# A change to a kernel

A Trainium2 kernel in raw Bass. Each change is traced through the code before it is run; then its result is given, and at the end why.

## The inputs

From the reference program:

~~~python
D_MODEL = 1024
BATCH = 1
SEQ = 256
DEPTH = 2
CTX_LEN = 256
GRID_W = 64
N_HEADS = 8
QK_NOPE = 64
QK_ROPE = 32
QK_HEAD = QK_NOPE + QK_ROPE
V_HEAD = 64
Q_LORA = 384
KV_LORA = 256
KV_IN = KV_LORA + QK_ROPE
ROPE_AXIS_DIM = QK_ROPE // 2
ROPE_THETA = 10000.0
Q_BLOCK = 128
POOL_WINDOWS = (2, 4, 8, 16)
POOL_GROUPS = 4
POOL_GROUP = 128
POOL_WIDTH = POOL_GROUPS * POOL_GROUP
AB_IN = Q_LORA + KV_IN + POOL_WIDTH
MIX_OUT = N_HEADS * V_HEAD + POOL_WIDTH
D_CONV = 1024
CONV_WIDTH = 3
PEER_HEADS = 8
PEER_N_KEYS = 128
PEER_TOPK = 16
PEER_D_KEY = 128
PEER_N_EXPERTS = PEER_N_KEYS * PEER_N_KEYS
PEER_CHUNK = 128
EPS = 1e-6
N_EVEN = (DEPTH + 1) // 2
N_ODD = DEPTH // 2
kernel_name = 'hybrid_mla_pool_shortconv_peer'
_drawn_inputs = setup_inputs
def setup_inputs(seed: int = 0) -> dict:
    key = jax.random.key(seed)
    ks = jax.random.split(key, 26)
    D = D_MODEL
    def nrm(k, shape, std):
        return std * jax.random.normal(k, shape, jnp.float32)
    return {
        'x': nrm(ks[0], (BATCH, SEQ, D), 1.0),
        'c': nrm(ks[1], (BATCH, D), 1.0),
        'ctx': nrm(ks[2], (BATCH, CTX_LEN, D), 1.0),
        'c_ctx': nrm(ks[3], (D,), 1.0),
        'mod_w': nrm(ks[4], (DEPTH, D, 6 * D), 0.5 * D ** -0.5),
        'mod_b': nrm(ks[5], (DEPTH, 6 * D), 0.02),
        'norm_mix': 1.0 + nrm(ks[6], (DEPTH, D), 0.02),
        'norm_ffn': 1.0 + nrm(ks[7], (DEPTH, D), 0.02),
        'ab_w_in': nrm(ks[8], (N_EVEN, D, AB_IN), D ** -0.5),
        'q_a_norm': 1.0 + nrm(ks[9], (N_EVEN, Q_LORA), 0.02),
        'q_b_w': nrm(ks[10], (N_EVEN, Q_LORA, N_HEADS * QK_HEAD), Q_LORA ** -0.5),
        'kv_a_norm': 1.0 + nrm(ks[11], (N_EVEN, KV_LORA), 0.02),
        'kv_b_w': nrm(ks[12], (N_EVEN, KV_LORA, N_HEADS * (QK_NOPE + V_HEAD)), KV_LORA ** -0.5),
        'q_norm': 1.0 + nrm(ks[13], (N_EVEN, QK_HEAD), 0.02),
        'k_norm': 1.0 + nrm(ks[14], (N_EVEN, QK_HEAD), 0.02),
        'pool_w': nrm(ks[15], (N_EVEN, POOL_GROUPS, POOL_GROUP, POOL_GROUP), POOL_GROUP ** -0.5),
        'pool_scale': 1.0 + nrm(ks[16], (N_EVEN, POOL_WIDTH), 0.1),
        'ab_w_out': nrm(ks[17], (N_EVEN, MIX_OUT, D), MIX_OUT ** -0.5),
        'c_w_in': nrm(ks[18], (N_ODD, D, 3 * D_CONV), D ** -0.5),
        'c_conv': nrm(ks[19], (N_ODD, CONV_WIDTH, D_CONV), CONV_WIDTH ** -0.5),
        'c_w_out': nrm(ks[20], (N_ODD, D_CONV, D), D_CONV ** -0.5),
        'peer_wq': nrm(ks[21], (DEPTH, D, PEER_HEADS * PEER_D_KEY), D ** -0.5),
        'peer_keys': nrm(ks[22], (DEPTH, PEER_HEADS, 2, PEER_N_KEYS, PEER_D_KEY // 2), (PEER_D_KEY // 2) ** -0.5),
        'peer_u': nrm(ks[23], (DEPTH, PEER_N_EXPERTS, D), D ** -0.5),
        'peer_v': nrm(ks[24], (DEPTH, PEER_N_EXPERTS, D), 1.0),
    }
def setup_inputs(seed=0):
    import zlib
    import numpy as np
    out = dict(_drawn_inputs(seed))
    spreads = {}
    factors = {'q_a_norm': 7.132, 'kv_a_norm': 4.494, 'q_norm': 8.0, 'k_norm': 6.998}
    for name, (base, spread) in spreads.items():
        noise = np.random.default_rng([zlib.crc32(name.encode()), seed]).standard_normal(out[name].shape)
        drawn = base * np.exp(spread * noise) if base else spread * noise
        out[name] = __import__('jax').numpy.asarray(drawn.astype(out[name].dtype))
    for name, factor in factors.items():
        out[name] = (out[name] * factor).astype(out[name].dtype)
    return out
~~~

## The kernel

This version passes the check below. Parts that the changes do not touch are left out, as marked.

~~~python
from contextlib import ExitStack
import numpy as np
import concourse.bass as bass
from concourse import mybir
F32 = mybir.dt.float32
F32R = mybir.dt.float32r
U32 = mybir.dt.uint32
ALU = mybir.AluOpType
ACT = mybir.ActivationFunctionType
AX = mybir.AxisListType
P = 128
D = 1024
NC = D // P
T = 256
TT = T // P
HEADS = 8
NOPE, ROPE, VH = 64, 32, 64
QH = NOPE + ROPE
Q_LORA, KV_LORA = 384, 256
QC, KVC = Q_LORA // P, KV_LORA // P
GROUPS = 4
WINDOWS = (2, 4, 8, 16)
PAD = 8
KEYS = 128
TOPK = 16
PICKS = HEADS * TOPK
EPS = 1e-6
HROWS = 3 * HEADS
LAYERS = 2
MODS = 6
ROWS = MODS * NC
SLOTS = 3
MSLOTS = 4
NEG = -3.0e38
STREAM = [("win", 9), ("wout", NC), ("wq0", HEADS), ("u0", KEYS), ("v0", KEYS),
          ("cin", 3 * NC), ("cout", NC), ("wq1", HEADS), ("u1", KEYS), ("v1", KEYS)]
TILE0, LINE0 = {}, {}
_n = _m = 0
for _name, _count in STREAM:
    TILE0[_name], LINE0[_name] = _n, _m
    _n += _count
    _m += _count if _name[0] != "v" else 0
COUNT = dict(STREAM)
TILES = _n
OUTS = [("ctx", KVC), ("rope", 2), ("qb", HEADS), ("kb", HEADS), ("vb", 4), ("poolw", GROUPS)]
OUT0, _n = {}, 0
for _name, _count in OUTS:
    OUT0[_name] = _n
    _n += _count
SECOND_SCORES, EXPS, SAFE, TURN, TURNED = 30, (30, 66), 96, 84, 90
TOPK_AT, PICKS_AT = (0, 38), (24, 62)
UNROLLED = 78
class Chain:
    def __init__(self, eng, sem):
        self.eng, self.sem, self.n, self.at = eng, sem, 0, None
    def value(self):
        return self.n if self.at is None else self.at + self.n
    def inc(self, ins):
        ins.then_inc(self.sem, 1)
        self.n += 1
    def wait(self):
        self.eng.wait_ge(self.sem, self.value())
    def __call__(self, ins):
        self.inc(ins)
        self.wait()
    def enter(self, i, per):
        self.start, self.per, self.at = self.n, per, i * per
    def leave(self, times):
        assert self.n - self.start == self.per
        self.n, self.at = self.start + times * self.per, None
NORM_BANK = (7, 5, 7, 6, 3, 3, 3)
NORM_CHUNKS = (NC, NC, QC, KVC, NC, NC, NC)
def norms_at(k):
    return [(0, 0, 0), (0, 0, 1), (0, 3, 0), (1, 0, 0), (1, 3, 0)][k]
def hybrid_kernel(nc, xT, ctxT, c_row, c_cols, mod_first, mod_t, mod_b, norms, win_t, wrope, qa_g, kva_g, q_g, k_g, qb_w, kvb_w, pool_w,
# ... lines 76 to 78 left out
    with ExitStack() as ctx:
        def sb(name, shape, dt=F32):
            return ctx.enter_context(nc.sbuf_tensor(name, shape, dt))
        class Sems(dict):
            def __missing__(self, name):
                self[name] = ctx.enter_context(nc.semaphore(name))
                return self[name]
        S = Sems()
        PS = ctx.enter_context(nc.psum_tensor("PS", [P, 8, 512], F32))
        W = [sb(f"W{i}", [P, D]) for i in range(SLOTS)]
        WH = [sb(f"WH{i}", [P, D], F32R) for i in range(SLOTS)]
        WL = [sb(f"WL{i}", [P, D], F32R) for i in range(SLOTS)]
# ... lines 91 to 93 left out
        ch_ = sb("ch", [P, 2, T], F32R)
        cl_ = sb("cl", [P, 2, T], F32R)
        big = sb("big", [P, KEYS * T])
        C = big[:].rearrange("p (k t) -> p k t", t=T)
        oh1 = sb("oh1", [P, 4, 4, KEYS])
        oh2 = sb("oh2", [P, 4, 4, KEYS])
        M = [o[:, 2 * j:2 * j + 2].rearrange("p a b c -> p (a b c)") for o in (oh1, oh2) for j in range(2)]
        at = [0]
        def scratch(n, shape_str=None, dt=None, **kw):
            a = big[:, at[0]:at[0] + n]
            at[0] += n
            assert at[0] <= KEYS * T, at[0]
            if dt is not None:
                a = a.bitcast(dt)
            return a.rearrange(shape_str, **kw) if shape_str else a
# ... lines 109 to 140 left out
        at[0] = conv_at
        conv_u = scratch(2 * (T + 2), "p (b t) -> p b t", b=2)
        conv_s = scratch(T)
        conv_h = scratch(2 * 3 * T, "p (b k t) -> p b k t", b=2, k=3)
        at[0] = KEYS * T - 7680
        first_taken = at[0] // T
        picks = scratch(TT * 3 * PICKS, "p (t k n) -> p t k n", t=TT, k=3)
        sel_v = scratch(2 * TOPK, "p (a k) -> p a k", a=2)
        sel_f = scratch(2 * PICKS, "p (a h k) -> p a h k", a=2, h=HEADS)
# ... lines 150 to 152 left out
        top = scratch(PICKS, "p (h k) -> p h k", h=HEADS)
        pos = scratch(PICKS, dt=U32)
        dig = scratch(2 * PICKS, "p (a n) -> p a n", U32, a=2)
        eq = scratch(PICKS * TOPK, "p (n j) -> p n j", j=TOPK)
        keys = scratch(HEADS * KEYS, "p (h k) -> p h k", h=HEADS)
        q = scratch(HEADS * T, "p (h t) -> p h t", t=T)
        rinv = sb("rinv", [P, T])
        small = sb("small", [P, 64])
        eps = sb("eps", [P, 1])
        ones = sb("ones", [P, P])
        zero = sb("zero", [P, P])
        ident = sb("ident", [P, P])
        iota = sb("iota", [P, P])
# ... lines 166 to 180 left out
        picksT = sb("picksT", [P, 3, T])
        second = sb("second", [P, 2, 4])
# ... lines 183 to 185 left out
        def _(e):
            def weights(name, j, i=None, per=6):
                n = TILE0[name] + j
                if i is None:
                    if n >= SLOTS:
                        e.wait_ge(S["low_ready"], n - SLOTS + 1)
                    s = src[name][j:j + 1]
                else:
                    e.wait_ge(S["low_ready"], per * i + n - SLOTS + 1)
                    s = src[name][bass.ds(per * i + j, 1)]
                e.dma_start(W[n % SLOTS][:], s.rearrange("a p n -> (a p) n")).then_inc(S[f"landed{n % SLOTS}"], 16)
            def rows_tile(m, i=None):
                if i is not None or m >= MSLOTS:
                    e.wait_ge(S["rows_used"], m - MSLOTS + 1 + (0 if i is None else 12 * i))
                s = (mod_first if m < 2 * NC else mod_t)[m:m + 1] if i is None else mod_t[bass.ds(12 * i + m, 1)]
                e.dma_start(M[m % MSLOTS], s.rearrange("a p n -> (a p) n")).then_inc(S[f"rows_landed{m % MSLOTS}"], 16)
# ... lines 202 to 232 left out
            for layer in range(LAYERS):
# ... lines 234 to 246 left out
                if layer == 0:
                    e.wait_ge(S["g_ready"], 4 + T // 4)
                    with e.Fori(0, 4) as i:
                        for j in range(24):
# ... lines 251 to 271 left out
        def _(e):
            nc.gpsimd.memset(ones[:], 1.0).then_inc(S["const"], 1)
            nc.gpsimd.memset(zero[:], 0.0).then_inc(S["const"], 1)
            nc.gpsimd.memset(eps[:], EPS).then_inc(S["const"], 1)
            nc.gpsimd.iota(iota[:], [[1, P]], base=0, channel_multiplier=0,
                           allow_small_or_imprecise_dtypes=True).then_inc(S["const"], 1)
            e.wait_ge(S["const"], 4)
            ch = Chain(e, S["pool_chain"])
            for layer in range(LAYERS):
                e.wait_ge(S["picksT"], 6 * (layer + 1))
                with e.Fori(0, T // 16) as i:
                    ch.enter(i, 2)
                    for b in (1, 3):
                        e.wait_ge(S["g_ready"], 4 * i + layer * (T // 4) + b + 1)
                        ch.inc(nc.gpsimd.tensor_copy(second[:, b // 2, :], picksT[:, 1, bass.ds(16 * i + 4 * b, 4)]))
                        ch.wait()
                        e.sem_inc(S["pool_turn"], 1)
                        for j in range(4):
                            ins = nc.gpsimd.tensor_scalar(oh2[:, b, j, :], iota[:], second[:, b // 2, j:j + 1], None,
                                                          ALU.is_equal)
                        ins.then_inc(S["oh_pool"], 1)
                    ch.leave(T // 16)
        @block.tensor
        def _(e):
            mm = nc.tensor.matmul
            def linear(name, j, i=None, per=6):
                n, line, up = TILE0[name] + j, LINE0[name] + j, 0 if i is None else per * i
                e.wait_ge(S["low_ready"], up + n + 1)
                if line >= 2 or i is not None:
                    e.wait_ge(S["taken"], up + line - 1)
                o = PS[:, line % 2, 0:T]
                h, l = WH[n % SLOTS], WL[n % SLOTS]
                for c in range(NC):
                    mm(o, h[:, c * P:(c + 1) * P], xh[:, c, :], start=c == 0, stop=False)
                    mm(o, h[:, c * P:(c + 1) * P], xl[:, c, :], start=False, stop=False)
                    ins = mm(o, l[:, c * P:(c + 1) * P], xh[:, c, :], start=False, stop=c == NC - 1)
                ins.then_inc(S["used"], 1)
            def out_bank(name, j):
                n = OUT0[name] + j
                if n >= 2:
                    e.wait_ge(S["out_taken"], n - 1)
                return 4 + n % 2
            def norm(k, width=T, first=0, last=None):
                n, at_ = NORM_CHUNKS[k], 1024 if k == 3 else 2048 if k in (1, 5) else 0
                last = n if last is None else last
                for c in range(first, last):
                    e.wait_ge(S["norm_sq"], sum(NORM_CHUNKS[:k]) + c + 1)
                    ins = mm(PS[:, NORM_BANK[k], 0:width], ones[:], sq[:, at_ + c * width:at_ + (c + 1) * width],
                             start=c == 0, stop=c == n - 1)
                if last == n:
                    ins.then_inc(S["norm_ss"], 1)
# ... lines 323 to 461 left out
            for layer in range(LAYERS):
                if layer == 1:
                    e.wait_ge(S["y_out0"], 2)
                    norm(5)
                    e.wait_ge(S["x_split"], 4)
                    with e.Fori(0, NC // 2) as i:
                        for j in range(6):
                            linear("cin", j, i)
                    e.wait_ge(S["x_split"], 5)
                    for n in range(NC):
                        linear("cout", n)
                        if n:
                            norm(6, first=n - 1, last=n)
                norm(4 if layer == 0 else 6, first=NC - 1)
                e.wait_ge(S["x_split"], 3 * (layer + 1))
                for h in range(HEADS):
                    linear(f"wq{layer}", h)
                u, v = f"u{layer}", f"v{layer}"
                def key_scores(t):
                    if t:
                        e.wait_ge(S["topk_read"], HEADS * (TT * layer + t))
                    for half in range(2):
                        lo = half * 64
                        for h in range(HEADS):
                            ins = mm(PS[:, 2 + 2 * half + h // 4, h % 4 * P:(h % 4 + 1) * P],
                                     q[lo:lo + 64, h, t * P:(t + 1) * P], keys[lo:lo + 64, h, :], start=True, stop=True)
                    ins.then_inc(S["scores_ready"], 1)
                def blocks(first, last):
                    with e.Fori(0, (last - first) // 6) as i:
                        for j in range(6):
                            linear(u, first + j, i)
                e.wait_ge(S["keys_landed"], 16 * (layer + 1))
                e.wait_ge(S["taken"], LINE0[u])
                key_scores(0)
                blocks(0, SECOND_SCORES)
                key_scores(1)
                blocks(SECOND_SCORES, TURN)
                for t in range(TT):
                    e.wait_ge(S["picks"], TT * layer + t + 1)
                    for k in range(3):
                        ins = nc.tensor.transpose(PS[:, 6 + t, k * P:(k + 1) * P], picks[:, t, k, :], ident[:])
                    ins.then_inc(S["picks_turned"], 1)
                blocks(TURN, 126)
                linear(u, 126)
                linear(u, 127)
                e.wait_ge(S["topk_read"], HEADS * TT * (layer + 1))
                with e.Fori(0, T // 16) as i:
                    for b in range(4):
                        n = layer * (T // 4)
                        e.wait_ge(S["g_taken"], 4 * i + n + b + 1)
                        if b % 2 == 0:
                            e.wait_ge(S["oh_dve"], 2 * i + n // 2 + b // 2 + 1)
                        else:
                            e.wait_ge(S["oh_act"], 2 * i + n // 2 + b // 2 + 1)
                            e.wait_ge(S["oh_pool"], 2 * i + n // 2 + b // 2 + 1)
                        for j in range(4):
                            ins = mm(PS[:, 2 + b, j * P:(j + 1) * P], oh2[:, b, j, :], oh1[:, b, j, :], start=True, stop=True)
                        ins.then_inc(S["g_ready"], 1)
                e.wait_ge(S["g_taken"], 4 + (layer + 1) * (T // 4))
                for b in range(4):
                    mm(PS[:, 2 + b, :], zero[:], x[:, 0:2, :], start=True, stop=False, skip_group_check=True)
                def second_product(j, i=None):
                    n, up = TILE0[v] + j, 0 if i is None else 6 * i
                    e.wait_ge(S["low_ready"], up + n + 1)
                    e.wait_ge(S["c_low"], up + layer * KEYS + j + 1)
                    h, l = WH[n % SLOTS], WL[n % SLOTS]
                    for t in range(TT):
# ... lines 529 to 549 left out
        def _(e):
            act = nc.scalar.activation
            ch = Chain(e, S["act_chain"])
            def high(n, up=0):
                if n >= SLOTS:
                    e.wait_ge(S["used"], up + n - SLOTS + 1)
                e.wait_ge(S[f"landed{n % SLOTS}"], 16 * (n // SLOTS + 1) + (0 if isinstance(up, int) else up_slots[0]))
                act(WH[n % SLOTS][:], W[n % SLOTS][:], ACT.Copy).then_inc(S["high_ready"], 1)
            up_slots = [0]
            def line(name, j, up=0):
                e.wait_ge(S["used"], up + TILE0[name] + j + 1)
                return PS[:, (LINE0[name] + j) % 2, 0:T]
            def ready(name, j):
                n = OUT0[name] + j
                e.wait_ge(S["out_ready"], n + 1)
                return PS[:, 4 + n % 2, :]
            def squares(a, n, at_=0, chunks=NC):
                act(sq[:, at_:at_ + n], a, ACT.Square).then_inc(S["norm_sq"], chunks)
            def root(k, n, width=T):
                e.wait_ge(S["norm_ss"], k + 1)
                if k in (2, 4, 5, 6):
                    e.wait_ge(S["norm_out"], 1 if k == 2 else k)
                r = rs[:, 0:T] if k == 1 else rs[:, 2 * T:4 * T] if k == 3 else rinv[:]
                act(r, PS[:, NORM_BANK[k], 0:width], ACT.Sqrt, bias=eps[:], scale=width / (n * P)).then_inc(S["norm_rt"], 1)
            def shifted(k, which):
                layer, r, _ = norms_at(which)
                for c in range(NC):
                    e.wait_ge(S["norm_t"], k * NC + c + 1)
                    a = layer * ROWS + r * NC + c
                    act(xh[:, c, :], xm[:, c, :], ACT.Identity, bias=mod[:, a:a + 1]).then_inc(S["norm_h"], 1)
# ... lines 580 to 639 left out
            def exps(k):
                e.wait_ge(S["att_m"], k + 1)
                if k >= 2:
                    e.wait_ge(S["att_t"], k - 1)
                act(pe2[:, k % 2, :], PS[:, k % 4, :], ACT.Exp, bias=small[:, k:k + 1],
                    accum_out=small[:, 16 + k:17 + k]).then_inc(S["att_exp"], 1)
# ... lines 646 to 655 left out
            def sums_squares(name, n):
                e.wait_ge(S["taken"], LINE0[name] + n + 1)
                squares(x[:, n, :], T, n * T, 1)
# ... lines 659 to 661 left out
            for layer in range(LAYERS):
                u, v = f"u{layer}", f"v{layer}"
                if layer == 1:
# ... lines 665 to 669 left out
                    with e.Fori(0, NC // 2) as i:
                        up_slots[0] = 32 * i
                        for j in range(6):
                            high(TILE0["cin"] + j + SLOTS, 6 * i)
                            n, k = divmod(j, 3)
                            if k == 0:
                                e.wait_ge(S["conv_taken"], 2 * i + n + 1)
                            act(conv_h[:, n, k, :], line("cin", j, 6 * i), ACT.Copy).then_inc(S["taken"], 1)
                    e.wait_ge(S["used"], TILE0["cout"])
                    for c in range(0, NC, 2):
# ... lines 680 to 686 left out
                for h in range(HEADS):
                    high(TILE0[f"wq{layer}"] + h + SLOTS)
                    act(q[:, h, :], line(f"wq{layer}", h), ACT.Copy).then_inc(S["taken"], 1)
                def blocks(first, last):
                    with e.Fori(0, (last - first) // 6) as i:
                        up_slots[0] = 32 * i
                        for j in range(6):
                            high(TILE0[u] + first + j + SLOTS, 6 * i)
                            act(C[:, bass.ds(6 * i + first + j, 1), :], line(u, first + j, 6 * i), ACT.Gelu)\
                                .then_inc(S["taken"], 1)
                def gate_exp(t):
                    e.wait_ge(S["gate_d"], TT * layer + t + 1)
                    act(picks[:, t, 2, :], top, ACT.Exp).then_inc(S["gate_e"], 1)
                blocks(0, EXPS[0])
                gate_exp(0)
                blocks(EXPS[0], EXPS[1])
                gate_exp(1)
                blocks(EXPS[1], SAFE)
                e.wait_ge(S["picks_turned"], TT * (layer + 1))
                blocks(SAFE, 126)
                for j in (126, 127):
                    high(TILE0[u] + j + SLOTS)
                    act(C[:, j, :], line(u, j), ACT.Gelu).then_inc(S["taken"], 1)
                e.wait_ge(S["picksT"], 6 * (layer + 1))
                with e.Fori(0, T // 16) as i:
                    ch.enter(i, 2)
                    for b in (1, 3):
                        e.wait_ge(S["g_ready"], 4 * i + layer * (T // 4) + b + 1)
                        for j in range(4):
                            ins = act(oh1[:, b, j, :], iota[:], ACT.Abs, scale=-1.0,
                                      bias=picksT[:, 0, bass.ds(16 * i + 4 * b + j, 1)])
                        ch(ins)
                        for j in range(4):
                            ins = act(oh1[:, b, j, :], oh1[:, b, j, :], ACT.Relu, scale=-1.0,
                                      bias=picksT[:, 2, bass.ds(16 * i + 4 * b + j, 1)])
                        ins.then_inc(S["oh_act"], 1)
                    ch.leave(T // 16)
                def c_high(j, up=0):
                    if j >= 2:
                        e.wait_ge(S["used"], up + TILE0[v] + j - 1)
                    src_ = C[:, j, :] if isinstance(up, int) else C[:, bass.ds(up + j, 1), :]
                    act(ch_[:, j % 2, :], src_, ACT.Copy).then_inc(S["c_high"], 1)
                e.wait_ge(S["g_taken"], 4 + (layer + 1) * (T // 4))
                c_high(0)
                c_high(1)
                with e.Fori(0, 20) as i:
                    up_slots[0] = 32 * i
# ... lines 734 to 746 left out
        def _(e):
            v_ = nc.vector
            ch = Chain(e, S["dve_chain"])
            tt, stt, ts = v_.tensor_tensor, v_.scalar_tensor_tensor, v_.tensor_scalar
            def low(n, up=0):
                e.wait_ge(S["high_ready"], up + n + 1)
                tt(WL[n % SLOTS][:], W[n % SLOTS][:], WH[n % SLOTS][:].bitcast(F32), ALU.subtract).then_inc(S["low_ready"], 1)
            def row(m, dst=None, i=None):
                e.wait_ge(S[f"rows_landed{m % MSLOTS}"], 16 * (m // MSLOTS + 1) + (0 if i is None else i))
                w = M[m % MSLOTS]
                v_.tensor_tensor_reduce(out=w, in0=w, in1=cb[:], scale=1.0, scalar=0.0, op0=ALU.mult, op1=ALU.add,
                                        accum_out=mod[:, m:m + 1] if dst is None else dst).then_inc(S["rows_used"], 1)
            def add_bias(first, last):
                e.wait_ge(S["rows_used"], last)
                ch(tt(mod[:, first:last], mod[:, first:last], modb[:, first:last], ALU.add))
            def line(name, j):
                e.wait_ge(S["used"], TILE0[name] + j + 1)
                return PS[:, (LINE0[name] + j) % 2, 0:T]
            def mrow(layer, k, col=0):
                a = layer * ROWS + k * NC
                return modx[:, k * NC:(k + 1) * NC] if col else mod[:, a:a + NC]
            def gains(k):
                layer, r, col = norms_at(k)
                ch(stt(aff[:, k, :], mrow(layer, r + 1, col), 1.0, nrm[:, 0 if r == 0 else 1, layer, :], ALU.add, ALU.mult))
            def norm(k, src_, dst, which=None, gain=None, chunks=NC, width=T):
                e.wait_ge(S["norm_rt"], k + 1)
                r = rs[:, 0:T] if k == 1 else rs[:, 2 * T:4 * T] if k == 3 else rinv[:]
                ch(v_.reciprocal(r, r))
                for c in range(chunks):
                    g = gain[:, c:c + 1] if which is None else aff[:, which, c:c + 1]
                    ch.inc(stt(dst[:, c, :], src_[:, c, :], g, r, ALU.mult, ALU.mult))
                ch.wait()
                if which is not None:
                    layer, r_, col = norms_at(which)
                    for c in range(chunks):
                        ch.inc(ts(dst[:, c, :], dst[:, c, :], mrow(layer, r_, col)[:, c:c + 1], None, ALU.add))
                    ch.wait()
                e.nop().then_inc(S["norm_out"], 1)
            def norm_split(k, n, which, keep=False):
                layer, r_, _ = norms_at(which)
                shift = mrow(layer, r_)
                e.wait_ge(S["norm_rt"], k + 1)
                ch(v_.reciprocal(rinv[:], rinv[:]))
                for c in range(NC):
                    stt(xm[:, c, :], x[:, c, :], aff[:, which, c:c + 1], rinv[:], ALU.mult, ALU.mult).then_inc(S["norm_t"], 1)
                for c in range(NC):
                    e.wait_ge(S["norm_h"], n * NC + c + 1)
                    ins = stt(xl[:, c, :], xm[:, c, :], shift[:, c:c + 1], xh[:, c, :].bitcast(F32), ALU.add, ALU.subtract)
                ins.then_inc(S["x_split"], 1)
                if keep:
                    for c in range(NC):
                        ch.inc(ts(xm[:, c, :], xm[:, c, :], shift[:, c:c + 1], None, ALU.add))
                    ch.wait()
                e.nop().then_inc(S["norm_out"], 1)
            def split(a, first=0, last=NC, done=True):
                ch(v_.tensor_copy(xh[:, first:last, :], a[:, first:last, :]))
                ins = tt(xl[:, first:last, :], a[:, first:last, :], xh[:, first:last, :].bitcast(F32), ALU.subtract)
                if done:
                    ins.then_inc(S["x_split"], 1)
            def residual(a, layer, r, n):
                return stt(x[:, n, :], a, mrow(layer, r)[:, n:n + 1], x[:, n, :], ALU.mult, ALU.add)
            v_.memset(small[:, 63:64], 0.0).then_inc(S["g_ready"], 4)
            v_.memset(small[:, 62:63], 0.0).then_inc(S["g_taken"], 4)
            v_.memset(small[:, 61:62], 0.0).then_inc(S["conv_taken"], 2)
            v_.memset(hp, 0.0)
            ch(v_.memset(sel, 0.0))
            ch(v_.memset(sel_r, 0.0))
            v_.memset(sel[:, HROWS - 1:HROWS], 1.0)
# ... lines 815 to 822 left out
            gains(0)
            gains(1)
            norm_split(0, 0, 0, keep=True)
            for n in range(SLOTS):
                low(n)
            norm(1, ctx_x, xmc, which=1)
            e.wait_ge(S["silu"], 2)
            for n in range(COUNT["win"]):
# ... lines 831 to 842 left out
            ch(tt(kr, kr, cos, ALU.mult))
            tt(kr, kr, rs[NOPE:QH, 0:T], ALU.add).then_inc(S["roped"], 1)
            e.wait_ge(S["roped"], 1)
            ch(v_.tensor_copy(k_all[NOPE:QH], kro[NOPE:QH, :].unsqueeze(1).broadcast_to([ROPE, HEADS, 2 * T])))
            e.wait_ge(S["taken"], COUNT["win"])
            for g, w in enumerate(WINDOWS):
                cur, n, size = hp[:, g, :], T + 2 * PAD, 1
# ... lines 850 to 858 left out
                ch(tt(pooled[:, g, :], pooled[:, g, :], hp[:, g, PAD:PAD + T], ALU.subtract))
            e.nop().then_inc(S["pooled"], GROUPS)
            e.wait_ge(S["rot"], 2)
            for n, b in enumerate((6, 0)):
# ... lines 863 to 880 left out
            def maxes(k):
                e.wait_ge(S["att_s"], k + 1)
                v_.tensor_reduce(small[:, k:k + 1], PS[:, k % 4, :], AX.X, ALU.max, negate=True).then_inc(S["att_m"], 1)
# ... lines 884 to 912 left out
            for layer in range(LAYERS):
# ... lines 914 to 957 left out
                def pair_topk(h):
                    e.nop().then_inc(S["topk_read"], 1)
                    ch(tt(cand.rearrange("p (a b) -> p a b", a=TOPK), sel_v[:, 0, :].unsqueeze(2).broadcast_to([P, TOPK, TOPK]),
                          sel_v[:, 1, :].unsqueeze(1).broadcast_to([P, TOPK, TOPK]), ALU.add))
                    ps = pos[:, h * TOPK:(h + 1) * TOPK]
                    ch(v_.max(top[:, h, 0:8], cand))
                    ch.inc(v_.max_index(ps[:, 0:8], top[:, h, 0:8], cand))
                    ch(v_.match_replace(rep, top[:, h, 0:8], cand, NEG))
                    ch(v_.max(top[:, h, 8:16], rep))
                    ch(v_.max_index(ps[:, 8:16], top[:, h, 8:16], rep))
                def find(t, part):
                    e4 = eq.rearrange("p (h k) j -> p h k j", h=HEADS)
                    half = 0 if part < 6 else 1
                    if part == 0:
                        ch(v_.tensor_copy(small[:, 0:8], top[:, :, 0]))
                        tt(top, top, small[:, 0:8].unsqueeze(2).broadcast_to([P, HEADS, TOPK]), ALU.subtract)\
                            .then_inc(S["gate_d"], 1)
                        ch(v_.tensor_copy(sel_f, sel_i))
                        ch(ts(dig[:, 0, :], pos, 4, None, ALU.logical_shift_right))
                        ch(ts(dig[:, 1, :], pos, 15, None, ALU.bitwise_and))
                    elif part in (1, 6):
                        ch(tt(eq, dig[:, half, :].unsqueeze(2).broadcast_to([P, PICKS, TOPK]),
                              iota[:, 0:TOPK].unsqueeze(1).broadcast_to([P, PICKS, TOPK]), ALU.is_equal))
                    elif part in (3, 8):
                        ch(tt(e4, e4, sel_f[:, half].unsqueeze(2).broadcast_to([P, HEADS, TOPK, TOPK]), ALU.mult))
                    elif part in (4, 10):
                        ch(v_.tensor_reduce(picks[:, t, half, :], eq, AX.X, ALU.add))
                    elif part == 12:
                        e.wait_ge(S["gate_e"], TT * layer + t + 1)
                        g = picks[:, t, 2, :].rearrange("p (h k) -> p h k", h=HEADS)
                        ch(v_.tensor_reduce(small[:, 8:16], g, AX.X, ALU.add))
                        ch(v_.reciprocal(small[:, 16:24], small[:, 8:16]))
                        tt(g, g, small[:, 16:24].unsqueeze(2).broadcast_to([P, HEADS, TOPK]), ALU.mult)\
                            .then_inc(S["picks"], 1)
                for j in range(UNROLLED):
                    low(TILE0[u] + j + SLOTS)
                    for t in range(TT):
                        h, part = divmod(j - TOPK_AT[t], 3)
                        if 0 <= h < HEADS:
# ... lines 997 to 999 left out
                                pair_topk(h)
                        if 0 <= j - PICKS_AT[t] <= 12:
                            find(t, j - PICKS_AT[t])
                def lows(first, last):
                    with e.Fori(0, (last - first) // 6) as i:
                        for j in range(6):
                            low(TILE0[u] + first + j + SLOTS, 6 * i)
                lows(UNROLLED, TURNED)
                for t in range(TT):
                    e.wait_ge(S["picks_turned"], TT * layer + t + 1)
                    for k in range(3):
                        v_.tensor_copy(picksT[:, k, t * P:(t + 1) * P], PS[:, 6 + t, k * P:(k + 1) * P])\
                            .then_inc(S["picksT"], 1)
                lows(TURNED, 126)
                for j in (126, 127):
                    low(TILE0[u] + j + SLOTS)
                e.wait_ge(S["picksT"], 6 * (layer + 1))
                e.wait_ge(S["taken"], LINE0[u] + KEYS)
                def one_hot(i, b):
                    e.wait_ge(S["g_ready"], 4 * i + layer * (T // 4) + b + 1)
                    tt(oh2[:, b], iota[:].unsqueeze(1).broadcast_to([P, 4, P]),
                       picksT[:, 1, bass.ds(16 * i + 4 * b, 4)].unsqueeze(2).broadcast_to([P, 4, P]), ALU.is_equal)
                    for j in range(4):
                        ins = ts(oh1[:, b, j, :], iota[:], picksT[:, 0, bass.ds(16 * i + 4 * b + j, 1)],
                                 picksT[:, 2, bass.ds(16 * i + 4 * b + j, 1)], ALU.is_equal, ALU.mult)
                    ins.then_inc(S["oh_dve"], 1)
                with e.Fori(0, T // 16) as i:
                    one_hot(i, 0)
                    one_hot(i, 2)
                    for b in range(4):
                        e.wait_ge(S["g_ready"], 4 * i + layer * (T // 4) + b + 5)
                        c = C[:, :, bass.ds(16 * i + 4 * b, 4)]
                        tt(c, PS[:, 2 + b, :].rearrange("p (t k) -> p k t", t=4), c, ALU.mult).then_inc(S["g_taken"], 1)
                def c_low(j, up=0):
                    e.wait_ge(S["c_high"], up + layer * KEYS + j + 1)
                    src_ = C[:, j, :] if isinstance(up, int) else C[:, bass.ds(up + j, 1), :]
                    tt(cl_[:, j % 2, :], src_, ch_[:, j % 2, :].bitcast(F32), ALU.subtract).then_inc(S["c_low"], 1)
                e.wait_ge(S["g_taken"], 4 + (layer + 1) * (T // 4))
                c_low(0)
                c_low(1)
                done = 0
# ... lines 1041 to 1073 left out
def tiles(w):
    n = w.shape[1] // P
    return w.reshape(NC, P, n, P).transpose(2, 1, 0, 3).reshape(n, P, D)
def rows(a, chunks):
    return a.reshape(chunks, P).T
def constants():
    ident = np.eye(P, dtype=np.float32)
# ... lines 1081 to 1095 left out
def kernel(**inputs):
# ... lines 1097 to 1099 left out
    ident, turn, cs, cnt = constants()
# ... lines 1101 to 1135 left out
    args = {k: nc.dram_tensor(k, v.shape, F32, kind="ExternalInput").ap() for k, v in arrays.items()}
    args["out"] = nc.dram_tensor("out", (P, NC, T), F32, kind="ExternalOutput").ap()
# ... lines 1138 to 1141 left out
~~~

## The check

Each version is built for the chip and then run in the instruction-level simulator with its race detector on. The run must end, and the outputs must be finite and agree with the reference within bounds. A version can fail by a data race, a semaphore race, a deadlock, NaN or inf, wrong values, a read of memory that it has not written, or a refusal by the build. The simulator fills memory that was never written with NaN and refuses most reads of bytes that still belong to an earlier tile. The race detector takes semaphore waits and drains, with what follows from them, as order. Queue order serves between TensorE's matmuls and transposes, except in the row-tile case below; on another engine it does not order a compute instruction's write after an earlier compute instruction's read, whatever the distance. It also counts as data races, when nothing orders them, two engines on one PSUM bank and 32-partition quadrant, reads included; two matmuls from different row tiles of one tiling mode into one bank and quadrant; and two Pool instructions in which different Q7 cores both read or both write the same 16 partitions, the cores being counted from each operand's start partition. A wait on an engine's compute instruction covers its earlier compute instructions. Most reads of SBUF or PSUM bytes last written under another tensor's name are refused, padding included.

## Change 1, to the kernel above

~~~diff
--- before.py
+++ after.py
@@ -47,9 +47,16 @@
 for _name, _count in OUTS:
     OUT0[_name] = _n
     _n += _count
-SECOND_SCORES, EXPS, SAFE, TURN, TURNED = 30, (30, 66), 96, 84, 90
-TOPK_AT, PICKS_AT = (0, 38), (24, 62)
-UNROLLED = 78
+TOPK_AT, PICKS_AT = (0, 36), (24, 60)
+SECOND_SCORES, EXPS, TURN = 30, (30, 66), 74
+MERGE = 78
+AFTER = ((0,), (1, 2), (3,), (4,), (5, 6), (7,))
+TAIL = 126
+def by_pool(j):
+    if j < MERGE:
+        return j % 3 == 2 and (j < PICKS_AT[0] or TOPK_AT[1] <= j < PICKS_AT[1])
+    return j < TAIL and j % 3 == 0
+POOL_LOWS = sum(by_pool(j) for j in range(KEYS))
 class Chain:
     def __init__(self, eng, sem):
         self.eng, self.sem, self.n, self.at = eng, sem, 0, None
@@ -97,6 +104,7 @@
         C = big[:].rearrange("p (k t) -> p k t", t=T)
         oh1 = sb("oh1", [P, 4, 4, KEYS])
         oh2 = sb("oh2", [P, 4, 4, KEYS])
+        ge = sb("ge", [P, 2, T])
         M = [o[:, 2 * j:2 * j + 2].rearrange("p a b c -> p (a b c)") for o in (oh1, oh2) for j in range(2)]
         at = [0]
         def scratch(n, shape_str=None, dt=None, **kw):
@@ -142,8 +150,8 @@
         conv_u = scratch(2 * (T + 2), "p (b t) -> p b t", b=2)
         conv_s = scratch(T)
         conv_h = scratch(2 * 3 * T, "p (b k t) -> p b k t", b=2, k=3)
-        at[0] = KEYS * T - 7680
-        first_taken = at[0] // T
+        at[0] = KEYS * T - 3584
+        scratch_at = at[0] // T
         picks = scratch(TT * 3 * PICKS, "p (t k n) -> p t k n", t=TT, k=3)
         sel_v = scratch(2 * TOPK, "p (a k) -> p a k", a=2)
         sel_f = scratch(2 * PICKS, "p (a h k) -> p a h k", a=2, h=HEADS)
@@ -153,9 +161,9 @@
         top = scratch(PICKS, "p (h k) -> p h k", h=HEADS)
         pos = scratch(PICKS, dt=U32)
         dig = scratch(2 * PICKS, "p (a n) -> p a n", U32, a=2)
-        eq = scratch(PICKS * TOPK, "p (n j) -> p n j", j=TOPK)
         keys = scratch(HEADS * KEYS, "p (h k) -> p h k", h=HEADS)
-        q = scratch(HEADS * T, "p (h t) -> p h t", t=T)
+        q = oh1[:].rearrange("p b j k -> p (b j k)").rearrange("p (h t) -> p h t", t=T)
+        eq = oh2[:].rearrange("p b j k -> p (b j k)").rearrange("p (n j) -> p n j", j=TOPK)
         rinv = sb("rinv", [P, T])
         small = sb("small", [P, 64])
         eps = sb("eps", [P, 1])
@@ -277,20 +285,39 @@
                            allow_small_or_imprecise_dtypes=True).then_inc(S["const"], 1)
             e.wait_ge(S["const"], 4)
             ch = Chain(e, S["pool_chain"])
+            def low(n, up=0):
+                e.wait_ge(S["high_ready"], up + n + 1)
+                nc.gpsimd.tensor_tensor(WL[n % SLOTS][:], W[n % SLOTS][:], WH[n % SLOTS][:].bitcast(F32), ALU.subtract)\
+                    .then_inc(S["pool_low"], 1)
             for layer in range(LAYERS):
+                u = TILE0[f"u{layer}"]
+                def one_hot(i, b):
+                    e.wait_ge(S["g_ready"], 8 * i + layer * (T // 4) + b + 1)
+                    ch.inc(nc.gpsimd.tensor_copy(second[:, b // 2 % 2, :], picksT[:, 1, bass.ds(32 * i + 4 * b, 4)]))
+                    ch.wait()
+                    e.sem_inc(S["pool_turn"], 1)
+                    for j in range(4):
+                        ins = nc.gpsimd.tensor_scalar(oh2[:, b % 4, j, :], iota[:], second[:, b // 2 % 2, j:j + 1], None,
+                                                      ALU.is_equal)
+                    ins.then_inc(S["oh_pool"], 1)
+                e.wait_ge(S["x_split"], (3, 6)[layer])
+                for j in range(MERGE, scratch_at, 12):
+                    nc.gpsimd.memset(C[:, j:j + 12, :], 1.0).then_inc(S["filled"], 1)
+                for j in range(MERGE):
+                    if by_pool(j):
+                        low(u + j + SLOTS)
+                e.wait_ge(S["picks_turned"], TT * (layer + 1))
+                nc.gpsimd.memset(C[:, scratch_at:, :], 1.0).then_inc(S["filled"], 1)
                 e.wait_ge(S["picksT"], 6 * (layer + 1))
-                with e.Fori(0, T // 16) as i:
-                    ch.enter(i, 2)
-                    for b in (1, 3):
-                        e.wait_ge(S["g_ready"], 4 * i + layer * (T // 4) + b + 1)
-                        ch.inc(nc.gpsimd.tensor_copy(second[:, b // 2, :], picksT[:, 1, bass.ds(16 * i + 4 * b, 4)]))
-                        ch.wait()
-                        e.sem_inc(S["pool_turn"], 1)
-                        for j in range(4):
-                            ins = nc.gpsimd.tensor_scalar(oh2[:, b, j, :], iota[:], second[:, b // 2, j:j + 1], None,
-                                                          ALU.is_equal)
-                        ins.then_inc(S["oh_pool"], 1)
-                    ch.leave(T // 16)
+                with e.Fori(0, 8) as i:
+                    ch.enter(i, 4)
+                    one_hot(i, 1)
+                    low(u + MERGE + SLOTS, 6 * i)
+                    one_hot(i, 3)
+                    one_hot(i, 5)
+                    low(u + MERGE + 3 + SLOTS, 6 * i)
+                    one_hot(i, 7)
+                    ch.leave(8)
         @block.tensor
         def _(e):
             mm = nc.tensor.matmul
@@ -495,28 +522,33 @@
                 key_scores(0)
                 blocks(0, SECOND_SCORES)
                 key_scores(1)
-                blocks(SECOND_SCORES, TURN)
-                for t in range(TT):
-                    e.wait_ge(S["picks"], TT * layer + t + 1)
-                    for k in range(3):
-                        ins = nc.tensor.transpose(PS[:, 6 + t, k * P:(k + 1) * P], picks[:, t, k, :], ident[:])
-                    ins.then_inc(S["picks_turned"], 1)
-                blocks(TURN, 126)
-                linear(u, 126)
-                linear(u, 127)
+                blocks(SECOND_SCORES, TURN // 6 * 6)
+                for j in range(TURN // 6 * 6, MERGE):
+                    if j == TURN:
+                        for t in range(TT):
+                            e.wait_ge(S["picks"], TT * layer + t + 1)
+                            for k in range(3):
+                                ins = nc.tensor.transpose(PS[:, 6 + t, k * P:(k + 1) * P], picks[:, t, k, :], ident[:])
+                            ins.then_inc(S["picks_turned"], 1)
+                    linear(u, j)
                 e.wait_ge(S["topk_read"], HEADS * TT * (layer + 1))
-                with e.Fori(0, T // 16) as i:
-                    for b in range(4):
-                        n = layer * (T // 4)
-                        e.wait_ge(S["g_taken"], 4 * i + n + b + 1)
-                        if b % 2 == 0:
-                            e.wait_ge(S["oh_dve"], 2 * i + n // 2 + b // 2 + 1)
-                        else:
-                            e.wait_ge(S["oh_act"], 2 * i + n // 2 + b // 2 + 1)
-                            e.wait_ge(S["oh_pool"], 2 * i + n // 2 + b // 2 + 1)
-                        for j in range(4):
-                            ins = mm(PS[:, 2 + b, j * P:(j + 1) * P], oh2[:, b, j, :], oh1[:, b, j, :], start=True, stop=True)
-                        ins.then_inc(S["g_ready"], 1)
+                with e.Fori(0, 8) as i:
+                    for j in range(6):
+                        linear(u, MERGE + j, i)
+                        for b in AFTER[j]:
+                            n = layer * (T // 4)
+                            e.wait_ge(S["g_taken"], 8 * i + n + b + 1)
+                            if b % 2 == 0:
+                                e.wait_ge(S["oh_dve"], 4 * i + n // 2 + b // 2 + 1)
+                            else:
+                                e.wait_ge(S["oh_act"], 4 * i + n // 2 + b // 2 + 1)
+                                e.wait_ge(S["oh_pool"], 4 * i + n // 2 + b // 2 + 1)
+                            for k in range(4):
+                                ins = mm(PS[:, 2 + b % 4, k * P:(k + 1) * P], oh2[:, b % 4, k, :], oh1[:, b % 4, k, :],
+                                         start=True, stop=True)
+                            ins.then_inc(S["g_ready"], 1)
+                for j in range(TAIL, KEYS):
+                    linear(u, j)
                 e.wait_ge(S["g_taken"], 4 + (layer + 1) * (T // 4))
                 for b in range(4):
                     mm(PS[:, 2 + b, :], zero[:], x[:, 0:2, :], start=True, stop=False, skip_group_check=True)
@@ -701,32 +733,45 @@
                 gate_exp(0)
                 blocks(EXPS[0], EXPS[1])
                 gate_exp(1)
-                blocks(EXPS[1], SAFE)
-                e.wait_ge(S["picks_turned"], TT * (layer + 1))
-                blocks(SAFE, 126)
-                for j in (126, 127):
-                    high(TILE0[u] + j + SLOTS)
-                    act(C[:, j, :], line(u, j), ACT.Gelu).then_inc(S["taken"], 1)
+                blocks(EXPS[1], MERGE)
+                def merged(j, up=0):
+                    high(TILE0[u] + j + SLOTS, up)
+                    e.wait_ge(S["ge_used"], up + layer * (KEYS - MERGE) + j - MERGE + 1)
+                    act(ge[:, j % 2, :], line(u, j, up), ACT.Gelu).then_inc(S["taken"], 1)
+                def one_hot(i, b):
+                    e.wait_ge(S["g_ready"], 8 * i + layer * (T // 4) + b + 1)
+                    for j in range(4):
+                        ins = act(oh1[:, b % 4, j, :], iota[:], ACT.Abs, scale=-1.0,
+                                  bias=picksT[:, 0, bass.ds(32 * i + 4 * b + j, 1)])
+                    ch(ins)
+                    for j in range(4):
+                        ins = act(oh1[:, b % 4, j, :], oh1[:, b % 4, j, :], ACT.Relu, scale=-1.0,
+                                  bias=picksT[:, 2, bass.ds(32 * i + 4 * b + j, 1)])
+                    ins.then_inc(S["oh_act"], 1)
                 e.wait_ge(S["picksT"], 6 * (layer + 1))
-                with e.Fori(0, T // 16) as i:
-                    ch.enter(i, 2)
-                    for b in (1, 3):
-                        e.wait_ge(S["g_ready"], 4 * i + layer * (T // 4) + b + 1)
-                        for j in range(4):
-                            ins = act(oh1[:, b, j, :], iota[:], ACT.Abs, scale=-1.0,
-                                      bias=picksT[:, 0, bass.ds(16 * i + 4 * b + j, 1)])
-                        ch(ins)
-                        for j in range(4):
-                            ins = act(oh1[:, b, j, :], oh1[:, b, j, :], ACT.Relu, scale=-1.0,
-                                      bias=picksT[:, 2, bass.ds(16 * i + 4 * b + j, 1)])
-                        ins.then_inc(S["oh_act"], 1)
-                    ch.leave(T // 16)
+                with e.Fori(0, 8) as i:
+                    ch.enter(i, 4)
+                    up_slots[0] = 32 * i
+                    one_hot(i, 1)
+                    merged(MERGE, 6 * i)
+                    one_hot(i, 3)
+                    merged(MERGE + 1, 6 * i)
+                    merged(MERGE + 2, 6 * i)
+                    one_hot(i, 5)
+                    merged(MERGE + 3, 6 * i)
+                    one_hot(i, 7)
+                    merged(MERGE + 4, 6 * i)
+                    merged(MERGE + 5, 6 * i)
+                    ch.leave(8)
+                for j in range(TAIL, KEYS):
+                    merged(j)
                 def c_high(j, up=0):
                     if j >= 2:
                         e.wait_ge(S["used"], up + TILE0[v] + j - 1)
                     src_ = C[:, j, :] if isinstance(up, int) else C[:, bass.ds(up + j, 1), :]
                     act(ch_[:, j % 2, :], src_, ACT.Copy).then_inc(S["c_high"], 1)
                 e.wait_ge(S["g_taken"], 4 + (layer + 1) * (T // 4))
+                e.wait_ge(S["ge_used"], (layer + 1) * (KEYS - MERGE) + 2)
                 c_high(0)
                 c_high(1)
                 with e.Fori(0, 20) as i:
@@ -794,6 +839,8 @@
                     ins = stt(xl[:, c, :], xm[:, c, :], shift[:, c:c + 1], xh[:, c, :].bitcast(F32), ALU.add, ALU.subtract)
                 ins.then_inc(S["x_split"], 1)
                 if keep:
+                    for n in range(SLOTS):
+                        low(n)
                     for c in range(NC):
                         ch.inc(ts(xm[:, c, :], xm[:, c, :], shift[:, c:c + 1], None, ALU.add))
                     ch.wait()
@@ -808,6 +855,7 @@
             v_.memset(small[:, 63:64], 0.0).then_inc(S["g_ready"], 4)
             v_.memset(small[:, 62:63], 0.0).then_inc(S["g_taken"], 4)
             v_.memset(small[:, 61:62], 0.0).then_inc(S["conv_taken"], 2)
+            v_.memset(small[:, 60:61], 0.0).then_inc(S["ge_used"], 2)
             v_.memset(hp, 0.0)
             ch(v_.memset(sel, 0.0))
             ch(v_.memset(sel_r, 0.0))
@@ -823,8 +871,6 @@
             gains(0)
             gains(1)
             norm_split(0, 0, 0, keep=True)
-            for n in range(SLOTS):
-                low(n)
             norm(1, ctx_x, xmc, which=1)
             e.wait_ge(S["silu"], 2)
             for n in range(COUNT["win"]):
@@ -989,8 +1035,13 @@
                         ch(v_.reciprocal(small[:, 16:24], small[:, 8:16]))
                         tt(g, g, small[:, 16:24].unsqueeze(2).broadcast_to([P, HEADS, TOPK]), ALU.mult)\
                             .then_inc(S["picks"], 1)
-                for j in range(UNROLLED):
-                    low(TILE0[u] + j + SLOTS)
+                def low_of_pool(j, i=0):
+                    done = layer * POOL_LOWS + sum(by_pool(k) for k in range(j + 1))
+                    e.wait_ge(S["pool_low"], 2 * i + done)
+                    e.nop().then_inc(S["low_ready"], 1)
+                for j in range(MERGE):
+                    if not by_pool(j):
+                        low(TILE0[u] + j + SLOTS)
                     for t in range(TT):
                         h, part = divmod(j - TOPK_AT[t], 3)
                         if 0 <= h < HEADS:
@@ -1000,41 +1051,53 @@
                                 pair_topk(h)
                         if 0 <= j - PICKS_AT[t] <= 12:
                             find(t, j - PICKS_AT[t])
-                def lows(first, last):
-                    with e.Fori(0, (last - first) // 6) as i:
-                        for j in range(6):
-                            low(TILE0[u] + first + j + SLOTS, 6 * i)
-                lows(UNROLLED, TURNED)
-                for t in range(TT):
-                    e.wait_ge(S["picks_turned"], TT * layer + t + 1)
-                    for k in range(3):
-                        v_.tensor_copy(picksT[:, k, t * P:(t + 1) * P], PS[:, 6 + t, k * P:(k + 1) * P])\
-                            .then_inc(S["picksT"], 1)
-                lows(TURNED, 126)
-                for j in (126, 127):
+                    if by_pool(j):
+                        low_of_pool(j)
+                    if j == TURN:
+                        for t in range(TT):
+                            e.wait_ge(S["picks_turned"], TT * layer + t + 1)
+                            for k in range(3):
+                                v_.tensor_copy(picksT[:, k, t * P:(t + 1) * P], PS[:, 6 + t, k * P:(k + 1) * P])\
+                                    .then_inc(S["picksT"], 1)
+                e.wait_ge(S["picksT"], 6 * (layer + 1))
+                fills = len(range(MERGE, scratch_at, 12)) + 1
+                e.wait_ge(S["filled"], fills * (layer + 1))
+                e.wait_ge(S["taken"], LINE0[u] + MERGE)
+                def one_hot(i, b):
+                    e.wait_ge(S["g_ready"], 8 * i + layer * (T // 4) + b + 1)
+                    tt(oh2[:, b % 4], iota[:].unsqueeze(1).broadcast_to([P, 4, P]),
+                       picksT[:, 1, bass.ds(32 * i + 4 * b, 4)].unsqueeze(2).broadcast_to([P, 4, P]), ALU.is_equal)
+                    for j in range(4):
+                        ins = ts(oh1[:, b % 4, j, :], iota[:], picksT[:, 0, bass.ds(32 * i + 4 * b + j, 1)],
+                                 picksT[:, 2, bass.ds(32 * i + 4 * b + j, 1)], ALU.is_equal, ALU.mult)
+                    ins.then_inc(S["oh_dve"], 1)
+                def times_block(j, up=0):
+                    e.wait_ge(S["taken"], up + LINE0[u] + j + 1)
+                    c = C[:, j, :] if isinstance(up, int) else C[:, bass.ds(up + j, 1), :]
+                    tt(c, ge[:, j % 2, :], c, ALU.mult).then_inc(S["ge_used"], 1)
+                def times_gates(i, b):
+                    e.wait_ge(S["g_ready"], 8 * i + layer * (T // 4) + b + 5)
+                    c = C[:, :, bass.ds(32 * i + 4 * b, 4)]
+                    tt(c, PS[:, 2 + b % 4, :].rearrange("p (t k) -> p k t", t=4), c, ALU.mult).then_inc(S["g_taken"], 1)
+                with e.Fori(0, 8) as i:
+                    one_hot(i, 0)
+                    for j in range(6):
+                        if not by_pool(MERGE + j):
+                            low(TILE0[u] + MERGE + j + SLOTS, 6 * i)
+                        times_block(MERGE + j, 6 * i)
+                        for b in AFTER[j]:
+                            times_gates(i, b)
+                        if j in (0, 2, 3):
+                            one_hot(i, (2, None, 4, 6)[j])
+                        if by_pool(MERGE + j):
+                            low_of_pool(MERGE + j, i)
+                for j in range(TAIL, KEYS):
                     low(TILE0[u] + j + SLOTS)
-                e.wait_ge(S["picksT"], 6 * (layer + 1))
-                e.wait_ge(S["taken"], LINE0[u] + KEYS)
-                def one_hot(i, b):
-                    e.wait_ge(S["g_ready"], 4 * i + layer * (T // 4) + b + 1)
-                    tt(oh2[:, b], iota[:].unsqueeze(1).broadcast_to([P, 4, P]),
-                       picksT[:, 1, bass.ds(16 * i + 4 * b, 4)].unsqueeze(2).broadcast_to([P, 4, P]), ALU.is_equal)
-                    for j in range(4):
-                        ins = ts(oh1[:, b, j, :], iota[:], picksT[:, 0, bass.ds(16 * i + 4 * b + j, 1)],
-                                 picksT[:, 2, bass.ds(16 * i + 4 * b + j, 1)], ALU.is_equal, ALU.mult)
-                    ins.then_inc(S["oh_dve"], 1)
-                with e.Fori(0, T // 16) as i:
-                    one_hot(i, 0)
-                    one_hot(i, 2)
-                    for b in range(4):
-                        e.wait_ge(S["g_ready"], 4 * i + layer * (T // 4) + b + 5)
-                        c = C[:, :, bass.ds(16 * i + 4 * b, 4)]
-                        tt(c, PS[:, 2 + b, :].rearrange("p (t k) -> p k t", t=4), c, ALU.mult).then_inc(S["g_taken"], 1)
+                    times_block(j)
                 def c_low(j, up=0):
                     e.wait_ge(S["c_high"], up + layer * KEYS + j + 1)
                     src_ = C[:, j, :] if isinstance(up, int) else C[:, bass.ds(up + j, 1), :]
                     tt(cl_[:, j % 2, :], src_, ch_[:, j % 2, :].bitcast(F32), ALU.subtract).then_inc(S["c_low"], 1)
-                e.wait_ge(S["g_taken"], 4 + (layer + 1) * (T // 4))
                 c_low(0)
                 c_low(1)
                 done = 0
~~~

### Trace

1. Hunks in order.
- Constants: `TOPK_AT` (0, 36), `PICKS_AT` (24, 60), `TURN` 74, `MERGE` 78, `AFTER`, `TAIL` 126, `by_pool`, `POOL_LOWS`.
- New SBUF tensor `ge` [P, 2, T].
- Scratch base moves to `KEYS * T - 3584`; `eq` moves onto `oh2`, `q` onto `oh1`.
- Pool: `low` (`high_ready`, `pool_low`), memsets of `C` (`filled`), one-hots in 8 trips (`oh_pool`, `pool_turn`).
- TensorE: transposes before block 74; blocks 78..125 interleaved with gate products in banks 2..5.
- ScalarE: `merged` writes `ge` and waits on `ge_used`.
- VectorE: seeds `ge_used`, moves the first three lows, adds `low_of_pool`, `times_block`, `times_gates`, and new one-hot trips.

2. Space and shapes. 29184 / 256 gives `scratch_at` = 114. The two removed allocations are 128·16 = 2048 and 8·256 = 2048 words, exactly 7680 − 3584, so the `assert at[0] <= KEYS * T` is no tighter. `oh1` and `oh2` hold 4·4·128 = 2048 words, which matches `q` and `eq`. `ge` adds 2 KiB per partition.

3. Fills. `range(78, 114, 12)` gives 78, 90, 102, covering rows 78..113. The last memset covers 114..127. So `fills` is 4 per layer, and VectorE's `e.wait_ge(S["filled"], fills * (layer + 1))` sees 4 and then 8. Can the last memset wipe live scratch? It waits for `picks_turned` = 2·(layer+1). Those transposes wait on `picks`, issued by the last `find` part at j = 72, and they follow both `key_scores`. Closed. The first three wait for `x_split` 3 or 6, the same level at which TensorE starts the PEER queries; who used those rows earlier is left out.

4. `q` and `eq` lifetimes. `key_scores(1)` is the last reader of `q`, and it precedes the transposes. Every one-hot writer waits for `picksT`, which follows `picks_turned`. `eq` is last read by `find(1, 10)`, a `ch` call at j = 70. Both are free in time. The `M` row tiles share these bytes, but layer 0's row loads are in left-out lines.

5. Second top-k now starts at 36 while `find(0, 12)` also runs at 36. The `for t` loop runs t = 0 first, and that part waits for `gate_e`, so `top` is free before `pair_topk` at 38. `dig` and `sel_f` were made at 24, and the last `eq` reduction was at 34. No collision here.

6. Pool lows. Below 78 the indices are 2, 5, ..., 23 and 38, ..., 59: 16. Above: 78, 81, ..., 123: 16. `POOL_LOWS` is 32, two per trip, agreeing with `2 * i + done`. Can the nop on `low_ready` overtake an unfinished VectorE low? Below 78 every such j has j % 3 = 2, where `pair_topk` ends in `ch(v_.max_index(...))`, a completion wait. In the loop, the nop at offset 0 follows `times_gates(i, 0)`, whose product waited for `oh_dve` of `one_hot(i, 0)`, issued after the previous trip's last low. At offset 3, `times_gates(i, 4)` gives the same through `one_hot(i, 4)`. So the increments are ordered.

7. Deadlock. First trip: TensorE does 78, batch 0, 79, batches 1 and 2, 80, batch 3, 81, batch 4, 82, batches 5 and 6, 83, batch 7. Pool's low of u+81 needs `high_ready` from `merged(78)`, which needs linear 78. VectorE's low of u+82 needs `merged(79)`, which needs linear 79. Batch 4 needs `g_taken` ≥ 5 (seed 4 plus batch 0), given at VectorE's offset 0. `merged(80)` needs `ge_used` ≥ 3, seed 2 plus block 78. In a middle trip, i = 3, `merged(96)` needs `ge_used` ≥ 19: seed 2 plus blocks 78..94, all earlier. In the last trip, i = 7, batch 7 is number 63, awaited as `g_ready` 68 = 4 + 64. No cycle appears.

8. One-hot slots. `one_hot(i, 4)` rewrites slot 0 after `g_ready` ≥ 8i+5, which is batch 8i finished. `oh_dve` counts 4 per trip in the order 0, 2, 4, 6, matching `4 * i + n // 2 + b // 2 + 1`. Banks `2 + b % 4` are rewritten only after `g_taken` of four batches earlier. Sound.

9. Values. Blocks below 78 hold their Gelu before the gates. Later blocks start at 1.0 and receive both factors, one from `times_block` and one from `times_gates`. Arithmetically this is the same product, provided each read-modify-write sees the previous one.

10. Does anything order those read-modify-writes? Both are VectorE and both work in place on `C`. `times_block` is `tt(c, ge[:, j % 2, :], c, ALU.mult)` on `C[:, j, :]`, all 256 tokens. `times_gates` uses `C[:, :, bass.ds(32 * i + 4 * b, 4)]`, all 128 blocks for four tokens. Trip 0, offset 0: `times_block(78)` writes row 78, then `times_gates(0, 0)` reads and writes `C[:, 78, 0:4]`. The two share four words per partition.

11. The only wait between them is `e.wait_ge(S["g_ready"], 8 * i + layer * (T // 4) + b + 5)`, here 5: batch 0. TensorE's batch 0 waits for linear 78, `g_taken` ≥ 1 (the seed) and `oh_dve` ≥ 1, and `one_hot(0, 0)` is issued before `times_block(78)`. Nothing in that chain waits for `times_block(78)`. `ge_used` is its only increment; only ScalarE waits on it in the printed lines, and the first such wait needing block 78 is `merged(80)`, after batch 0. So batch 0 may be finished before `times_block(78)` starts.

12. Does queue order rescue the pair? The Trainium skill's Vector page says the pipeline flush does not make a same-engine read-after-write safe: an operation reading what the previous one wrote can see stale values unless a semaphore, or an intervening operation, separates them. No VectorE operation stands between these two. The hold on differing start quadrants does not apply, since all operands start at partition 0. The check also refuses queue order for a write after an earlier read, and `times_gates` writes words that `times_block` reads.

13. Other pairs. The next trip's `times_block(84)` reads tokens that `times_gates(0, 7)` wrote. Its `taken` wait leads to linear 84, behind batch 7, whose `g_taken` wait reaches only batch 3, so `times_gates(0, 7)` is not covered either. In the old code the gate multiplies touched disjoint columns and `C` was complete beforehand through `taken` of all blocks, so this hazard is new. At the end, `c_low` follows ScalarE's waits on both `g_taken` and `ge_used`, hence ordered.

14. Weighing. Counts, slots, lifetimes and progress agree as far as printed. The unordered overlap of `times_block` and `times_gates` is met in the first trip of layer 0 on every schedule and needs no unseen line. Wrong values could follow on silicon, but the detector meets the conflict first. The forecast is a data race on `C`.

Verdict before the run: it fails with a data race (chance of passing: 8 in 100).

### Result

The version failed with a data race.

~~~text
RaceCondition: Single-core race (core 0)
READ(big) without proper synchronization with prior op WRITE(big) which is DVE instruction #643, but this READ is only synchronized with DVE instructions through #642.
Prior Instruction I-8823 : DVE TensorTensor out=[dt.float32@big_set:R[DVE_tmp_8830][[32768, 128], [1, 256]]] in=[dt.float32@ge_set:[[512, 128], [1, 256]], dt.float32@big_set:R[DVE_tmp_8830][[32768, 128], [1, 256]]] op=AluOpType.mult  update:S[ge_used]++1
Current Instruction I-8835 : DVE TensorTensor out=[dt.float32@big_set:R[DVE_tmp_8836][[32768, 128], [256, 128], [1, 4]]] in=[dt.float32@PS_set+1024:[[4096, 128], [1, 128], [128, 4]], dt.float32@big_set:R[DVE_tmp_8836][[32768, 128], [256, 128], [1, 4]]] op=AluOpType.mult  update:S[g_taken]++1
~~~

## Trying a fix

Steps 10 to 13 found it: DVE #643 (I-8823) is `times_block` writing `big`, and I-8835 is `times_gates` reading it, synchronized only through #642. Waits on `ge_used` and `g_taken` must order both directions, tail included; merged progress stays.

~~~diff
--- before.py
+++ after.py
@@ -1085,5 +1085,7 @@
                         if not by_pool(MERGE + j):
                             low(TILE0[u] + MERGE + j + SLOTS, 6 * i)
+                        e.wait_ge(S["g_taken"], 8 * i + layer * (T // 4) + AFTER[j][0] + 4)
                         times_block(MERGE + j, 6 * i)
+                        e.wait_ge(S["ge_used"], 6 * i + layer * (KEYS - MERGE) + j + 3)
                         for b in AFTER[j]:
                             times_gates(i, b)
@@ -1094,4 +1096,5 @@
                 for j in range(TAIL, KEYS):
                     low(TILE0[u] + j + SLOTS)
+                    e.wait_ge(S["g_taken"], 4 + (layer + 1) * (T // 4))
                     times_block(j)
                 def c_low(j, up=0):
~~~

Before each block multiply, `g_taken` counts its seed 4 and all earlier gate batches; after it, `ge_used` counts seed 2 and that block. Every wait names increments already issued on VectorE, so no cycle arises. Batches share no tokens and blocks share no rows, so no further pairs need order. The remaining risk is hidden: early fills of `C` or the moved `q` and `eq` may conflict with left-out lines. A pass is likely. Chance of passing: 80 in 100.

The patched version passed the check.

The passing run confirms that the added waits satisfy the check; the patched version was not run on a chip. The patch cures the fault: each wait names completion of the conflicting multiply. It keeps the merged loop. The `g_taken` and `ge_used` waits were tried only together, so neither is proven alone. In the tail, the wait before block 127 repeats that of 126.

## Why change 1 failed

The deciding rule is the check's: on VectorE, queue order alone does not order these overlapping accesses. Before the change, `taken` of all blocks completed `C` first, and gate multiplies took disjoint columns.

On a chip the outcome is unclear: the Vector page says same-engine read-after-write is unsafe without a semaphore, but its measured stale bytes are a just-written tail or a `[P,1]` scalar.

The trace in hindsight. The forecast was right, for the right cause. Steps 10 and 11 decided it: the overlap of one row with four token columns, and a `g_ready` wait that reaches back only to `one_hot(0, 0)`.

The "38" of step 5 and the nop ordering below 78 in step 6 rest on the left-out lines before `pair_topk(h)`; step 4 leaves the `M` tiles open. The patched version keeps those parts, and the check raised nothing there. Step 13's reverse pair was reported by no run; the patched version adds a `g_taken` wait for it.

To carry over. When a change makes one engine other than TensorE update a buffer in place in two crossing directions, find for each update a semaphore wait or a drain that covers the earlier updates that it overlaps, in both directions; a wait on another engine's product may reach back only to an earlier instruction.
